# Forget-gate bias moved from broadcast bias tiles into the score matmul, with a shared causal mask tile

A Trainium2 kernel in raw Bass, reviewed for correctness before it was run.

## The reference

~~~python
import math
import jax, jax.numpy as jnp
from jax import lax
import numpy as np
D_MODEL = 1024
BATCH = 1
SEQ = 512
DEPTH = 2
N_MIXERS = 2
N_HEADS = 16
HEAD_DIM = D_MODEL // N_HEADS
ATTN_WIDTH = N_HEADS * HEAD_DIM
Q_BLOCK = 128
CONV_WIDTH = D_MODEL
CONV_TAPS = 3
PLE_DIM = 256
N_ATTN_LAYERS = (DEPTH + 1) // 2
N_CONV_LAYERS = DEPTH // 2
ATTN_IN_COLS = 4 * ATTN_WIDTH + N_HEADS
CONV_IN_COLS = 4 * CONV_WIDTH
RMS_EPS = 1e-6
kernel_name = "fox_shortconv_interleaved_hybrid"
def rmsnorm(x, g):
    xf = x.astype(jnp.float32)
    y = xf * lax.rsqrt(jnp.mean(xf * xf, axis=-1, keepdims=True) + RMS_EPS)
    return (y * g.astype(jnp.float32)).astype(x.dtype)
def fox_attention(q, k, v, log_f):
    b, s, h, dh = q.shape
    nb = s // Q_BLOCK
    scale = 1.0 / math.sqrt(dh)
    c = jnp.cumsum(log_f, axis=1)
    c_keys = jnp.transpose(c, (0, 2, 1))
    q_blocks = jnp.transpose(q.reshape(b, nb, Q_BLOCK, h, dh), (1, 0, 2, 3, 4))
    c_blocks = jnp.transpose(c.reshape(b, nb, Q_BLOCK, h), (1, 0, 3, 2))
    starts = jnp.arange(nb, dtype=jnp.int32) * Q_BLOCK
    k_pos = jnp.arange(s, dtype=jnp.int32)
    def one_block(args):
        qi, ci, start = args
        logits = jnp.einsum('bqhd,bkhd->bhqk', qi, k).astype(jnp.float32) * scale
        logits = logits + ci[..., :, None] - c_keys[:, :, None, :]
        q_pos = start + jnp.arange(Q_BLOCK, dtype=jnp.int32)
        causal = k_pos[None, :] <= q_pos[:, None]
        logits = jnp.where(causal[None, None], logits, -jnp.inf)
        probs = jax.nn.softmax(logits, axis=-1)
        return jnp.einsum('bhqk,bkhd->bqhd', probs.astype(v.dtype), v)
    out = lax.map(one_block, (q_blocks, c_blocks, starts))
    return jnp.transpose(out, (1, 0, 2, 3, 4)).reshape(b, s, h, dh)
def fox_mixer(h, w_in, b_f, w_out):
    b, s, _ = h.shape
    proj = h @ w_in
    q = proj[..., 0 * ATTN_WIDTH:1 * ATTN_WIDTH].reshape(b, s, N_HEADS, HEAD_DIM)
    k = proj[..., 1 * ATTN_WIDTH:2 * ATTN_WIDTH].reshape(b, s, N_HEADS, HEAD_DIM)
    v = proj[..., 2 * ATTN_WIDTH:3 * ATTN_WIDTH].reshape(b, s, N_HEADS, HEAD_DIM)
    z = proj[..., 3 * ATTN_WIDTH:4 * ATTN_WIDTH]
    f_logit = proj[..., 4 * ATTN_WIDTH:].astype(jnp.float32) + b_f.astype(jnp.float32)
    log_f = jax.nn.log_sigmoid(f_logit)
    o = fox_attention(q, k, v, log_f).reshape(b, s, ATTN_WIDTH)
    return (o * jax.nn.silu(z)) @ w_out
def causal_depthwise_conv(u, w):
    s = u.shape[1]
    u_pad = jnp.pad(u, ((0, 0), (CONV_TAPS - 1, 0), (0, 0)))
    y = u_pad[:, 0:s] * w[0]
    for tap in range(1, CONV_TAPS):
        y = y + u_pad[:, tap:tap + s] * w[tap]
    return y
def conv_mixer(h, w_in, conv_w, w_out):
    proj = h @ w_in
    gate_b = proj[..., 0 * CONV_WIDTH:1 * CONV_WIDTH]
    gate_c = proj[..., 1 * CONV_WIDTH:2 * CONV_WIDTH]
    h_in = proj[..., 2 * CONV_WIDTH:3 * CONV_WIDTH]
    z = proj[..., 3 * CONV_WIDTH:4 * CONV_WIDTH]
    y = gate_b * causal_depthwise_conv(gate_c * h_in, conv_w)
    return (y * jax.nn.silu(z)) @ w_out
def setup_inputs(seed: int = 0) -> dict:
    key = jax.random.key(seed)
    ks = jax.random.split(key, 16)
    f32 = jnp.float32
    d = D_MODEL
    x = jax.random.normal(ks[0], (BATCH, SEQ, d), f32)
    p = jax.random.normal(ks[1], (DEPTH, BATCH, SEQ, PLE_DIM), f32)
    attn_w_in = jax.random.normal(ks[2], (N_ATTN_LAYERS, d, ATTN_IN_COLS), f32) * d ** -0.5
    attn_b_f = jax.random.uniform(ks[3], (N_ATTN_LAYERS, N_HEADS), f32, 1.0, 4.0)
    attn_w_out = jax.random.normal(ks[4], (N_ATTN_LAYERS, ATTN_WIDTH, d), f32) * ATTN_WIDTH ** -0.5
    conv_w_in = jax.random.normal(ks[5], (N_CONV_LAYERS, d, CONV_IN_COLS), f32) * d ** -0.5
    conv_kernel = jax.random.normal(ks[6], (N_CONV_LAYERS, CONV_TAPS, CONV_WIDTH), f32) * CONV_TAPS ** -0.5
    conv_w_out = jax.random.normal(ks[7], (N_CONV_LAYERS, CONV_WIDTH, d), f32) * CONV_WIDTH ** -0.5
    norm_pre = 1.0 + 0.05 * jax.random.normal(ks[8], (DEPTH, d), f32)
    norm_post = 1.0 + 0.05 * jax.random.normal(ks[9], (DEPTH, d), f32)
    pe_norm = 1.0 + 0.05 * jax.random.normal(ks[10], (DEPTH, d), f32)
    pe_w_gate = jax.random.normal(ks[11], (DEPTH, d, d), f32) * d ** -0.5
    pe_w_proj = jax.random.normal(ks[12], (DEPTH, PLE_DIM, d), f32) * PLE_DIM ** -0.5
    return {"x": x, "p": p,
            "attn_w_in": attn_w_in, "attn_b_f": attn_b_f, "attn_w_out": attn_w_out,
            "conv_w_in": conv_w_in, "conv_kernel": conv_kernel, "conv_w_out": conv_w_out,
            "norm_pre": norm_pre, "norm_post": norm_post,
            "pe_norm": pe_norm, "pe_w_gate": pe_w_gate, "pe_w_proj": pe_w_proj}
def reference(x, p, attn_w_in, attn_b_f, attn_w_out, conv_w_in, conv_kernel, conv_w_out,
              norm_pre, norm_post, pe_norm, pe_w_gate, pe_w_proj):
    for i in range(DEPTH):
        h = rmsnorm(x, norm_pre[i])
        j = i // N_MIXERS
        if i % N_MIXERS == 0:
            y = fox_mixer(h, attn_w_in[j], attn_b_f[j], attn_w_out[j])
        else:
            y = conv_mixer(h, conv_w_in[j], conv_kernel[j], conv_w_out[j])
        x = x + rmsnorm(y, norm_post[i])
        gate = jax.nn.sigmoid(rmsnorm(x, pe_norm[i]) @ pe_w_gate[i])
        x = x + gate * (p[i] @ pe_w_proj[i])
    return x
_drawn_inputs = setup_inputs
def setup_inputs(seed=0):
    import zlib
    import numpy as np
    out = dict(_drawn_inputs(seed))
    spreads = {}
    factors = {'pe_norm': 5.23}
    for name, (base, spread) in spreads.items():
        noise = np.random.default_rng([zlib.crc32(name.encode()), seed]).standard_normal(out[name].shape)
        drawn = base * np.exp(spread * noise) if base else spread * noise
        out[name] = __import__('jax').numpy.asarray(drawn.astype(out[name].dtype))
    for name, factor in factors.items():
        out[name] = (out[name] * factor).astype(out[name].dtype)
    return out
~~~

## The kernel before

This version passed the check below.

Parts that the change does not touch are left out, as marked.

~~~python
from contextlib import ExitStack
import numpy as np
import concourse.bass as bass
from concourse import mybir
F32 = mybir.dt.float32
F32R = mybir.dt.float32r
ALU = mybir.AluOpType
ACT = mybir.ActivationFunctionType
P = 128
SEQ = 512
D = 1024
KT = D // P
TT = SEQ // P
HEADS = 16
DH = D // HEADS
PAIRS = HEADS // 2
PLE = 256
PLE_KT = PLE // P
TAPS = 3
EPS = 1e-6
MASKED = -1e30
RING = 4
RAW = 2
LOGIT_BUFS = 4
PT_STEP = (TT - 1) * P
PLE_STEPS = KT // 2
WIDE = 2
STEP_QKVZ = 0
TAIL_STEPS = 2 * (KT - 1) + PLE_STEPS
STEP_OUT = [STEP_QKVZ + 4 * PAIRS, STEP_QKVZ + 4 * PAIRS + TAIL_STEPS + 4 * KT]
STEP_PLE = [s + KT - 1 for s in STEP_OUT]
STEP_GATE = [s + PLE_STEPS for s in STEP_PLE]
STEP_CONV = STEP_OUT[0] + TAIL_STEPS
SLOT_QKVZ = 0
SLOT_OUT = [SLOT_QKVZ + 4 * PAIRS, SLOT_QKVZ + 4 * PAIRS + 6 * KT]
SLOT_GATE = [s + KT for s in SLOT_OUT]
SLOT_CONV = SLOT_GATE[0] + KT
SLOTS = SLOT_GATE[1] + KT
PLE_AFTER = [6, 8]
F_PART = 32
TR_BANKS = 3
SUM_IN_PSUM = 3
USE_V = 0
USE_T = -8
ACT_H = [0, 3 * KT]
ACT_U = [KT, 4 * KT]
ACT_G = [2 * KT, 5 * KT]
SCORE_AT = {0: 0, 1: 1, 2: 2, 3: 3, 6: 4, 7: 5, 8: 6, 9: 7}
TRANSPOSE_AT = {3: 0, 4: 1, 5: 2, 6: 3, 9: 4, 10: 5, 11: 6, 12: 7}
PV_AT = {8: 0, 13: 1}
SUM_AT = {9: 0, 14: 1}
WEIGHTS_AT = 2
V_AT = 14
GROUPS = 16
PLE_COPY_AT = {1: [0], 2: [1], 3: [3]}
PLE_COPY_BEHIND = {2: [2]}
P_AT = 4
NORM_AFTER = KT - 3
SUMS = {1: [0], 3: [2, 1], 5: [4]}
MEANS = {3: 3, 5: 4}
TURN_0_WEIGHTS = {5: [0], 8: [1], 14: [2, 3]}
WARM = 11
LO_TILES = 2
def wait(eng, sem, count):
    if not isinstance(count, int) or count > 0:
        eng.wait_ge(sem, count)
def stream(slot):
    return slot + sum(slot > s + after for s in SLOT_OUT for after in PLE_AFTER)
def ple_stream(l, k):
    return stream(SLOT_OUT[l] + PLE_AFTER[k]) + 1
def tile_step(first, m):
    return first + m - (m > WIDE)
def trunk(nc, xT_in, pT_in, weights, f_in, b_f_in, pre_in, post_in, pe_in, taps_in, outT):
    negc_dram = nc.dram_tensor("negc_scratch", [HEADS, SEQ], F32).ap()
    ctx = ExitStack()
    with ctx:
        def sb(name, shape, dt=F32, at=ctx):
            return at.enter_context(nc.sbuf_tensor(name, shape, dt))
        def sem(name):
            return ctx.enter_context(nc.semaphore(name))
        xT = sb("xT", [P, KT, SEQ])
        act_hi = [sb(f"act{i}_hi", [P, KT, SEQ], F32R) for i in range(2)]
        act_lo = [sb(f"act{i}_lo", [P, KT, SEQ], F32R) for i in range(2)]
        w_raw = [sb(f"w_raw{i}", [P, KT, P]) for i in range(RAW)]
        w_hi = [sb(f"w_hi{i}", [P, KT, P], F32R) for i in range(RING)]
        w_lo = [sb(f"w_lo{i}", [P, KT, P], F32R) for i in range(RING)]
        ident = sb("ident", [P, P])
        future = sb("future", [P, P])
        mean_f = sb("mean_f", [P, P])
        g_pre = sb("g_pre", [P, 2, KT])
        g_post = sb("g_post", [P, 2, KT])
        g_pe = sb("g_pe", [P, 2, KT])
        taps = sb("taps", [P, TAPS, KT])
        rs = sb("rs", [P, SEQ])
        b_f = sb("b_f", [HEADS, 1])
        gap = sb("gap", [P, LOGIT_BUFS])
        nmax = sb("nmax", [P, LOGIT_BUFS])
# ... lines 98 to 102 left out
        ln_ms = sb("ln_ms", [P, SEQ], at=norms)
        f_part = ExitStack()
        f_raw = sb("f_raw", [P, KT, F_PART], at=f_part)
        f_w = sb("f_w", [P, KT, 2 * F_PART], F32R, f_part)
        f_min = sb("f_min", [HEADS, SEQ], at=f_part)
        f_half = sb("f_half", [HEADS, SEQ], at=f_part)
        f_x = [sb(f"f_x{i}", [HEADS, SEQ], at=f_part) for i in range(2)]
        f_abs = sb("f_abs", [HEADS, SEQ], at=f_part)
        f_ln = sb("f_ln", [HEADS, SEQ], at=f_part)
        f_negc = f_abs
        x_sq = [sb(f"x_sq{k}", [P, SEQ], at=f_part) for k in range(KT)]
        f_part.close()
        late = ExitStack()
        conv = ExitStack()
        cv_c = sb("cv_c", [P, SEQ], at=conv)
        cv_w = sb("cv_w", [P, TAPS - 1 + SEQ], at=conv)
        cv_y = [sb(f"cv_y{i}", [P, SEQ], at=conv) for i in range(2)]
        cv_z = sb("cv_z", [P, SEQ], at=conv)
        cv_t = sb("cv_t", [P, SEQ], at=conv)
# ... lines 122 to 139 left out
        o_half = sb("o_half", [P, SEQ], at=attn)
        o_u = sb("o_u", [P, SEQ], at=attn)
        v_st = sb("v_st", [P, TT, 4 * DH], F32R, attn)
        scaled = [sb(f"scaled{i}", [P, SEQ], at=attn) for i in range(2)]
        z_tanh = sb("z_tanh", [P, SEQ], at=attn)
        z_silu = sb("z_silu", [P, SEQ], at=attn)
        q_hi = [[sb(f"q_hi{b}{h}", [P, SEQ], F32R, attn) for h in range(2)] for b in range(2)]
        q_lo = [[sb(f"q_lo{b}{h}", [P, SEQ], F32R, attn) for h in range(2)] for b in range(2)]
        k_st = [[sb(f"k_st{b}{h}", [P, SEQ], F32R, attn) for h in range(2)] for b in range(2)]
        bias = [sb(f"bias{h}", [P, TT, SEQ], at=attn) for h in range(2)]
        attn.close()
        ps_pj = [ctx.enter_context(nc.psum_tensor(f"ps_pj{i}", [P, SEQ], F32)) for i in range(2)]
        ps_sc = [ctx.enter_context(nc.psum_tensor(f"ps_sc{i}", [P, SEQ], F32)) for i in range(2)]
        ps_tr = [ctx.enter_context(nc.psum_tensor(f"ps_tr{i}", [P, SEQ], F32)) for i in range(TR_BANKS)]
        ps_o = ctx.enter_context(nc.psum_tensor("ps_o", [P, SEQ], F32))
        ps_wide = ps_tr[2]
        ps_ple = [ps_sc[0], ps_sc[1], ps_tr[0], ps_tr[1]]
        x_loaded = [sem(f"x_loaded{k}") for k in range(KT)]
        f_loaded = sem("f_loaded")
# ... lines 159 to 173 left out
        tr_free = [sem(f"tr_free{i}") for i in range(TR_BANKS)]
        consts = sem("consts")
        x_sq_act = sem("x_sq_act")
        x_sum = sem("x_sum")
        act_hi_done = sem("act_hi_done")
        act_ready = sem("act_ready")
        f_chain = sem("f_chain")
        f_act = sem("f_act")
        negc_stored = sem("negc_stored")
        bias_loaded = [sem(f"bias_loaded{h}") for h in range(2)]
        bias_ready = [sem(f"bias_ready{h}") for h in range(2)]
        q_hi_done = sem("q_hi_done")
        q_lo_done = sem("q_lo_done")
        k_hi_done = sem("k_hi_done")
        qk_ready = sem("qk_ready")
        v_hi_done = sem("v_hi_done")
        z_tanh_done = sem("z_tanh_done")
        sc_done = sem("sc_done")
        logit_ready = sem("logit_ready")
        exp_done = sem("exp_done")
# ... lines 194 to 217 left out
        block = ctx.enter_context(nc.Block())
        def count(c, per, m0, jj):
            return c + per * m0 + 2 * per * jj
        def halved(c, per, m0, jj):
# ... lines 222 to 234 left out
        def causal(pt, i):
            part = pt[:, i * P:i * P + PT_STEP * (i + 1)]
            return part.rearrange("p (k c) -> p k c", c=PT_STEP)[:, :, 0:P]
        @block.sync
        def _(sp):
            def load_slot(slot, place):
                wait(sp, w_ready, slot - RAW + 1)
                src = weights[bass.ds(slot, 1), :, :].rearrange("o p (k c) -> p (o k) c", c=P)
                sp.dma_start(w_raw[place % RAW][:], src).then_inc(w_loaded[place % RAW], 16)
            def load_bias(a, h):
                wait(sp, logit_ready, 8 * a - 8 + 4 * h + 4)
                for i in range(TT):
                    n = (i + 1) * P
                    row = negc_dram[bass.ds(2 * a + h, 1), 0:n]
                    sp.dma_start(bias[h][:, i, 0:n], row.to_broadcast([P, n])).then_inc(bias_loaded[h], 16)
            for k in range(KT):
                sp.dma_start(xT[:, k, :], xT_in[k]).then_inc(x_loaded[k], 16)
                if k == 0:
                    sp.dma_start(g_pre[:], pre_in).then_inc(g_loaded[0], 16)
                    sp.dma_start(f_raw[:], f_in).then_inc(f_loaded, 16)
            sp.dma_start(b_f[:], b_f_in).then_inc(g_loaded[1], 16)
            for slot in range(4):
                load_slot(slot, slot)
            sp.wait_ge(f_chain, 1)
            sp.dma_start(negc_dram, f_negc[:]).then_inc(negc_stored, 16)
            sp.wait_ge(negc_stored, 16)
            load_slot(4, 4)
            load_bias(0, 0)
            load_slot(5, 5)
            load_slot(6, 6)
            load_bias(0, 1)
            sp.dma_start(g_post[:], post_in).then_inc(g_loaded[2], 16)
            sp.dma_start(g_pe[:], pe_in).then_inc(g_loaded[3], 16)
            sp.dma_start(taps[:], taps_in).then_inc(g_loaded[4], 16)
            for slot in range(7, 10):
                load_slot(slot, slot)
            def turn(m):
                load_bias(m, 0)
                load_slot(6 + 4 * m, 6)
                load_slot(7 + 4 * m, 7)
                load_bias(m, 1)
                load_slot(8 + 4 * m, 8)
                load_slot(9 + 4 * m, 9)
            with sp.Fori(1, PAIRS) as m:
                turn(m)
            after = stream(SLOT_CONV) + RAW
            for slot in range(6 + 4 * PAIRS, after):
                load_slot(slot, slot)
                if slot == 7 + 4 * PAIRS:
                    sp.wait_ge(act_ready, ACT_U[0] + KT)
                    sp.dma_start(p_in[:], pT_in[0]).then_inc(p_loaded, 16)
            with sp.Fori(0, KT) as m:
                for j in range(4):
                    load_slot(4 * m + after + j, after + j)
            sp.wait_ge(p_ready, 1)
            sp.dma_start(p_in[:], pT_in[1]).then_inc(p_loaded, 16)
            for slot in range(after + 4 * KT, stream(SLOTS)):
                load_slot(slot, slot)
            for m in range(KT):
                for i, tokens in enumerate(parts(1, m)):
                    sp.wait_ge(x_new, 3 * KT + m + i + 1)
                    sp.dma_start(outT[m, :, tokens], xT[:, m, tokens]).then_inc(stored, 16)
            sp.wait_ge(stored, 16 * (KT + 1))
        @block.gpsimd
        def _(pool):
            nc.gpsimd.memset(ident[:], 0.0).then_inc(consts, 1)
            pool.wait_ge(consts, 1)
            nc.gpsimd.affine_select(out=ident[:], in_=ident[:], compare_op=ALU.not_equal, fill=1.0, base=0,
                                    pattern=[[-1, P]], channel_multiplier=1).then_inc(consts, 1)
            nc.gpsimd.memset(mean_f[:], 1.0 / D).then_inc(consts, 1)
            nc.gpsimd.memset(future[:], 0.0).then_inc(consts, 1)
            pool.wait_ge(consts, 4)
            nc.gpsimd.affine_select(out=future[:], in_=future[:], compare_op=ALU.is_ge, fill=MASKED, base=0,
                                    pattern=[[-1, P]], channel_multiplier=1).then_inc(consts, 1)
            pool.wait_ge(consts, 5)
            def weight_lo(slot, place):
                pool.wait_ge(w_hi_done, slot + stream(place) - place + 1)
                if place in [slot + 4 for slot in SLOT_GATE]:
                    pool.wait_ge(w_ready, stream(place))
                for k in range(0, KT, LO_TILES):
                    tiles = slice(k, k + LO_TILES)
                    last = nc.gpsimd.tensor_tensor(w_lo[place % RING][:, tiles], w_raw[stream(place) % RAW][:, tiles],
                                                   w_hi[place % RING][:, tiles], ALU.subtract)
                last.then_inc(w_ready, 1)
            def mask(a, h):
                pool.wait_ge(bias_loaded[h], 64 * a + 64)
                for i in range(TT):
                    diagonal = bias[h][:, i, i * P:(i + 1) * P]
                    nc.gpsimd.tensor_tensor(diagonal, diagonal, future[:], ALU.add).then_inc(bias_ready[h], 1)
            def turn(m):
                weight_lo(3 + 4 * m, 3)
                weight_lo(4 + 4 * m, 4)
                mask(m, 0)
                weight_lo(5 + 4 * m, 5)
                weight_lo(6 + 4 * m, 6)
                mask(m, 1)
            pool.wait_ge(f_hi_done, 1)
            nc.gpsimd.tensor_tensor(f_w[:, :, F_PART:2 * F_PART], f_raw[:], f_w[:, :, 0:F_PART], ALU.subtract
                                    ).then_inc(f_ready, 1)
            pool.wait_ge(act_ready, KT)
            for slot in range(3):
                weight_lo(slot, slot)
            with pool.Fori(0, PAIRS) as m:
                turn(m)
            weight_lo(SLOT_OUT[0] + 3, SLOT_OUT[0] + 3)
            def add_square(n):
                if n % KT > 0:
                    pool.wait_ge(sq_ready, n - n // KT)
                    pool.wait_ge(acc_done, n)
                    nc.gpsimd.tensor_tensor(acc[:], acc[:], sq[n % 2][:], ALU.add).then_inc(acc_done, 1)
            for l in range(2):
                for m in range(KT):
# ... lines 347 to 356 left out
        def _(act):
# ... lines 358 to 381 left out
            def norm_scale(n, out, power=-0.5):
                act.wait_ge(ms_done, n + 1)
                nc.scalar.activation(ln_ms[:], ps_o[:], ACT.Ln, bias=EPS).then_inc(ln_done, 1)
                act.wait_ge(ln_done, n + 1)
                nc.scalar.activation(out, ln_ms[:], ACT.Exp, scale=power).then_inc(rs_ready, 1)
            def norm_keep():
                nc.scalar.activation(rs[:], ln_ms[:], ACT.Exp, scale=-0.5).then_inc(rs_kept, 1)
            act.wait_ge(f_done, 1)
            nc.scalar.copy(f_half[:], ps_sc[0][F_PART:F_PART + HEADS, :]).then_inc(f_half_done, 1)
            norm_scale(0, rs[:])
            weight_hi(1, 1)
            act.wait_ge(g_loaded[1], 16)
            act.wait_ge(f_scaled, 1)
            nc.scalar.activation(f_abs[:], f_x[1][:], ACT.Abs, bias=b_f[:]).then_inc(f_act, 1)
            act.wait_ge(f_act, 1)
            nc.scalar.activation(f_ln[:], f_abs[:], ACT.Exp, scale=-1.0).then_inc(f_act, 1)
            act.wait_ge(f_act, 2)
            nc.scalar.activation(f_ln[:], f_ln[:], ACT.Ln, bias=1.0).then_inc(f_act, 1)
            nc.scalar.preload_act_table(ACT.Tanh)
            weight_hi(2, 2)
            def score_exp(u, m0, jj):
                act.wait_ge(logit_ready, count(u + 1 - 8, 8, m0, jj))
                b, n = u % LOGIT_BUFS, (u % TT + 1) * P
                nc.scalar.activation(logit[b][:, 0:n], logit[b][:, 0:n], ACT.Exp, scale=-1.0, bias=nmax[:, b:b + 1],
                                     accum_out=rsum[:, b:b + 1]).then_inc(exp_done, 1)
            def pt_round(u, m0, jj):
                n = USE_T + 9 * m0 + u
                act.wait_ge(tr_done, count(USE_T + u + 1, 9, m0, jj))
                if u % TT == 0:
                    wait(act, pv_done, count(u // TT - 2, 2, m0, jj))
                i = u % TT
                nc.scalar.copy(causal(pt_hi, i), ps_tr[n % TR_BANKS][:, 0:(i + 1) * P].rearrange("p (k c) -> p k c", c=P)
                               ).then_inc(pt_hi_done, 1)
            def head_half(h, m0, jj):
                act.wait_ge(pv_done, count(h - 1, 2, m0, jj))
                wait(act, o_free, count(h + 1 - 4, 2, m0, jj))
                own, other = slice(h * DH, h * DH + DH), slice(DH - h * DH, 2 * DH - h * DH)
                nc.scalar.copy(o_half[own, :], ps_o[other, :]).then_inc(o_half_done, 1)
            def turn(m0, jj, project, attend):
                m = m0 + 2 * jj
                b = m0 % 2
                s = STEP_QKVZ + 4 * m0
                for g in range(GROUPS):
# ... lines 425 to 432 left out
                    if g in (4, 5) and project:
                        h = g - 4
                        act.wait_ge(pj_free[s % 2], halved(STEP_QKVZ, 4, m0, jj) + 1)
                        for r in range(2):
                            last = nc.scalar.copy(q_hi[b][h][r * DH:r * DH + DH, :], scaled[0][h * DH:h * DH + DH, :])
                        last.then_inc(q_hi_done, 1)
                    if g == 8 and project:
                        act.wait_ge(pj_free[(s + 1) % 2], halved(STEP_QKVZ + 1, 4, m0, jj) + 1)
                        for h in range(2):
                            own = slice(h * DH, h * DH + DH)
                            last = nc.scalar.copy(k_st[b][h][own, :], scaled[1][own, :])
                        last.then_inc(k_hi_done, 1)
                    if g == WEIGHTS_AT and not project:
                        weight_hi(SLOT_OUT[0] + 3, SLOT_OUT[0] + 3)
# ... lines 447 to 472 left out
            def square(n, src):
# ... lines 474 to 479 left out
                else:
                    wait(act, acc_done, n - 1)
                    nc.scalar.activation(sq[n % 2][:], src, ACT.Square).then_inc(sq_ready, 1)
            for l in range(2):
# ... lines 484 to 487 left out
                for m in range(KT):
# ... lines 489 to 499 left out
                    if m != WIDE:
                        last.then_inc(pj_free[s % 2], 1)
                    if m < KT - 1:
                        weight_hi(SLOT_OUT[l] + m + 4, SLOT_OUT[l] + m + 4)
# ... lines 504 to 524 left out
                def gate_copy(m):
                    wait(act, g_scaled, (WIDE + 1) * l)
                    s = STEP_GATE[l] + m
                    act.wait_ge(pj_done, s + 1)
# ... lines 529 to 568 left out
                            weight_hi(4 * m + slot, slot)
                        sz = STEP_CONV + 3
                        act.wait_ge(pj_free[sz % 2], sz // 2 + 1 + 2 * m)
                        nc.scalar.activation(cv_t[:], cv_z[:], ACT.Tanh, scale=0.5).then_inc(cz_tanh, 1)
                        act.wait_ge(cv_self, 6 * m + 6)
                        nc.scalar.copy(act_hi[0][:, bass.ds(m, 1), :], cv_z[:].rearrange("p (o c) -> p o c", o=1)
                                       ).then_inc(act_hi_done, 1)
        @block.vector
        def _(dve):
            added = 0
            for k in range(KT):
                dve.wait_ge(act_hi_done, k + 1)
                nc.vector.scalar_tensor_tensor(act_lo[0][:, k, :], xT[:, k, :], g_pre[:, 0, k:k + 1],
                                               act_hi[0][:, k, :], ALU.mult, ALU.subtract
                                               ).then_inc(act_ready, 1)
                for other in SUMS.get(k, []):
                    dve.wait_ge(x_sq_act, k + 1)
                    wait(dve, x_sum, added)
                    nc.vector.tensor_tensor(x_sq[k][:], x_sq[other][:], x_sq[k][:], ALU.add).then_inc(x_sum, 1)
                    added += 1
            dve.wait_ge(f_half_done, 1)
            nc.vector.tensor_tensor(f_x[0][:], ps_sc[0][0:HEADS, :], f_half[:], ALU.add).then_inc(f_sum, 1)
            dve.wait_ge(rs_ready, 1)
            dve.wait_ge(f_sum, 1)
            nc.vector.tensor_tensor(f_x[1][:], f_x[0][:], rs[0:HEADS, :], ALU.mult).then_inc(f_scaled, 1)
            dve.wait_ge(g_loaded[1], 16)
            dve.wait_ge(f_scaled, 1)
            nc.vector.tensor_scalar(f_min[:], f_x[1][:], b_f[:], 0.0, ALU.add, ALU.min).then_inc(f_floor, 1)
            dve.wait_ge(f_floor, 1)
            dve.wait_ge(f_act, 3)
            nc.vector.tensor_tensor_scan(f_negc[:], f_ln[:], f_min[:], 0.0, ALU.add, ALU.subtract).then_inc(f_chain, 1)
            def score_logits(u, m0, jj):
                h, i, b, n = u // TT, u % TT, u % LOGIT_BUFS, (u % TT + 1) * P
                dve.wait_ge(sc_done, count(u + 1 - 8, 8, m0, jj))
                if i == 0:
                    dve.wait_ge(bias_ready[h], count(0, 4, m0, jj))
                if u >= LOGIT_BUFS:
                    dve.wait_ge(tr_done, count(USE_T + u - 4 + 1, 9, m0, jj))
                else:
                    wait(dve, tr_done, count(USE_T - 9 + u + 4 + 1, 9, m0, jj))
                nc.vector.memset(gap[:, b:b + 1], 0.0)
                nc.vector.tensor_tensor_reduce(out=logit[b][:, 0:n], in0=ps_sc[u % 2][:, 0:n], in1=bias[h][:, i, 0:n],
                                               scale=-1.0, scalar=3e38, op0=ALU.add, op1=ALU.min,
                                               accum_out=nmax[:, b:b + 1]).then_inc(logit_ready, 1)
            def normalise(u, m0, jj):
                b, n = u % LOGIT_BUFS, (u % TT + 1) * P
                dve.wait_ge(exp_done, count(u + 1 - 8, 8, m0, jj))
                nc.vector.reciprocal(rrec[:, b:b + 1], rsum[:, b:b + 1]).then_inc(rec_done, 1)
                dve.wait_ge(rec_done, count(u + 1 - 8, 8, m0, jj))
                nc.vector.tensor_scalar(logit[b][:, 0:n], logit[b][:, 0:n], rrec[:, b:b + 1], None, ALU.mult
                                        ).then_inc(prob_ready, 1)
            def pt_rest(u, m0, jj):
                n, i = USE_T + 9 * m0 + u, u % TT
                dve.wait_ge(pt_hi_done, count(u + 1 - 8, 8, m0, jj))
                nc.vector.tensor_tensor(causal(pt_lo, i), ps_tr[n % TR_BANKS][:, 0:(i + 1) * P].rearrange("p (k c) -> p k c", c=P),
                                        causal(pt_hi, i), ALU.subtract).then_inc(tr_free[n % TR_BANKS], 1)
            def head_sum(h, m0, jj):
                dve.wait_ge(o_half_done, count(h - 1, 2, m0, jj))
                own = slice(h * DH, h * DH + DH)
                nc.vector.tensor_tensor(o_u[own, :], ps_o[own, :], o_half[own, :], ALU.add).then_inc(o_free, 1)
            def turn(m0, jj, project, attend):
                m = m0 + 2 * jj
                b = m0 % 2
                s = STEP_QKVZ + 4 * m0
                def scale(j):
                    bank = (s + j) % 2
                    dve.wait_ge(pj_done, count(STEP_QKVZ + j + 1, 4, m0, jj))
                    nc.vector.scalar_tensor_tensor(scaled[j % 2][:], ps_pj[bank][:], DH ** -0.5 if j == 0 else 1.0,
                                                   rs[:], ALU.mult, ALU.mult).then_inc(pj_free[bank], 1)
                for g in range(GROUPS):
# ... lines 639 to 650 left out
                        normalise(SCORE_AT[g - 1], m0, jj)
                    if attend and g in TRANSPOSE_AT:
                        pt_rest(TRANSPOSE_AT[g], m0, jj)
                    if g == 2 and attend:
                        dve.wait_ge(z_tanh_done, m)
                        nc.vector.scalar_tensor_tensor(z_silu[:], z_tanh[:], 1.0, scaled[1][:], ALU.add, ALU.mult)
                    if g in (5, 6) and project:
                        h = g - 5
                        dve.wait_ge(q_hi_done, count(h + 1, 2, m0, jj))
                        for r in range(2):
                            part = slice(h * DH, h * DH + DH)
                            last = nc.vector.tensor_tensor(q_lo[b][h][r * DH:r * DH + DH, :], scaled[0][part, :],
                                                           q_hi[b][h][part, :], ALU.subtract)
                        if h == 1:
                            last.then_inc(q_lo_done, 1)
                    if g in (9, 10) and project:
                        h = g - 9
                        dve.wait_ge(k_hi_done, m + 1)
                        own, other = slice(h * DH, h * DH + DH), slice(DH - h * DH, 2 * DH - h * DH)
                        last = nc.vector.tensor_tensor(k_st[b][h][other, :], scaled[1][own, :],
                                                       k_st[b][h][own, :], ALU.subtract)
                        if h == 1:
                            last.then_inc(qk_ready, 1)
                    if attend and g - 1 in SUM_AT:
                        head_sum(SUM_AT[g - 1], m0, jj)
                    if attend and g == GROUPS - 1:
                        dve.wait_ge(o_free, count(0, 2, m0, jj))
                        nc.vector.scalar_tensor_tensor(o_u[:], o_u[:], 0.5, z_silu[:], ALU.mult, ALU.mult
                                                       ).then_inc(u_ready, 1)
                    if g == GROUPS - 1 and project:
# ... lines 681 to 684 left out
                        for h in range(2):
                            last = nc.vector.tensor_tensor(dst[:, :, h, 1 - h, :], src[:, :, h, :],
                                                           dst[:, :, h, h, :], ALU.subtract)
                        last.then_inc(tr_free[n % TR_BANKS], 1)
                    if attend and g == GROUPS - 1:
                        dve.wait_ge(act_hi_done, m + KT)
                        tile = bass.ds(m - 1, 1)
                        nc.vector.tensor_tensor(act_lo[1][:, tile, :], o_u[:].rearrange("p (o c) -> p o c", o=1),
                                                act_hi[1][:, tile, :], ALU.subtract).then_inc(act_ready, 1)
            turn(0, 0, True, False)
            turn(1, 0, True, True)
# ... lines 696 to 700 left out
            def add_square(n):
                if n % KT > 0:
# ... lines 703 to 705 left out
                    out = acc if n % KT == KT - 1 else total
                    nc.vector.tensor_tensor(out[:], total[:], sq[n % 2][:], ALU.add).then_inc(acc_done, 1)
            def chain(ins):
                ins.then_inc(v_self, 1)
                chained[0] += 1
                return chained[0]
            for l in range(2):
                a_g, a_h = (act_hi[l], act_lo[l]), (act_hi[1 - l], act_lo[1 - l])
                def weight_lo(position, lo, hi):
                    dve.wait_ge(w_hi_done, position + 1)
                    dve.wait_ge(w_ready, position)
                    raw = w_raw[position % RAW][:].rearrange("p k c -> p (k c)")
                    nc.vector.tensor_tensor(lo, raw, hi, ALU.subtract).then_inc(w_ready, 1)
                def slot_lo(slot):
                    lo, hi = (w[slot % RING][:].rearrange("p k c -> p (k c)") for w in (w_lo, w_hi))
# ... lines 721 to 723 left out
                for m in range(KT):
# ... lines 725 to 730 left out
                    if m == P_AT:
                        dve.wait_ge(p_hi_done, l + 1)
                        nc.vector.tensor_tensor(p_lo[:], p_in[:], p_hi[:], ALU.subtract).then_inc(p_ready, 1)
                slot_lo(SLOT_GATE[l] + 3)
                dve.wait_ge(rs_ready, 3 * l + 2)
                links = {}
                for m in range(-1, KT + 1):
                    if 0 <= m < KT:
                        dve.wait_ge(v_self, links[m])
                        nc.vector.tensor_tensor(xT[:, m, :], xT[:, m, :], t_a[m % 2][:], ALU.add).then_inc(x_new, 1)
                    if m > 0:
                        dve.wait_ge(act_hi_done, ACT_G[l] + m)
# ... lines 743 to 772 left out
                for m in range(KT):
# ... lines 774 to 781 left out
                    for i, tokens in enumerate(parts(l, m)):
# ... lines 783 to 788 left out
                        nc.vector.scalar_tensor_tensor(xT[:, m, tokens], gated[:, tokens], 0.5, xT[:, m, tokens],
                                                       ALU.mult, ALU.add).then_inc(x_new, 1)
                gate_rest(KT - 2)
                gate_rest(KT - 1)
# ... lines 793 to 798 left out
                with dve.Fori(0, KT) as m:
# ... lines 800 to 811 left out
                    nc.vector.scalar_tensor_tensor(cv_y[1][:], cv_w[:, 1:1 + SEQ], taps[:, 1, bass.ds(m, 1)],
                                                   cv_y[0][:], ALU.mult, ALU.add).then_inc(cv_self, 1)
                    dve.wait_ge(cv_self, 6 * m + 2)
                    nc.vector.scalar_tensor_tensor(cv_y[0][:], cv_w[:, 0:SEQ], taps[:, 0, bass.ds(m, 1)],
                                                   cv_y[1][:], ALU.mult, ALU.add).then_inc(cv_self, 1)
                    dve.wait_ge(cv_self, 6 * m + 3)
                    dve.wait_ge(pj_done, 4 * m + s[2] + 1)
# ... lines 819 to 833 left out
                    nc.vector.tensor_tensor(act_lo[0][:, tile, :], cv_z[:].rearrange("p (o c) -> p o c", o=1),
                                            act_hi[0][:, tile, :], ALU.subtract).then_inc(act_ready, 1)
        @block.tensor
        def _(pe):
            def products(bank, place, a, ks, first, last, w=None, tokens=slice(0, SEQ)):
                for k in ks:
                    w_h = w_hi[place % RING][:, k, :] if w is None else w[k][0]
# ... lines 841 to 847 left out
            def transposes(n, tiles):
                for t, tile in enumerate(tiles):
                    last = nc.tensor.transpose(ps_tr[n % TR_BANKS][:, t * P:(t + 1) * P], tile, ident[:])
                last.then_inc(tr_done, 1)
            def norm_mean(n):
                pe.wait_ge(acc_done, KT * n)
                nc.tensor.matmul(ps_o[:], mean_f[:], acc[:], start=True, stop=True).then_inc(ms_done, 1)
            pe.wait_ge(consts, 3)
            for _ in range(WARM):
                nc.tensor.matmul(ps_tr[1][:, 0:P], mean_f[:], mean_f[:], start=True, stop=True)
# ... lines 858 to 883 left out
            def turn(m0, jj, project, attend):
                b = m0 % 2
                for g in range(GROUPS):
                    j = g // 4
                    s = STEP_QKVZ + 4 * m0 + j
                    if attend and g in TRANSPOSE_AT:
                        u = TRANSPOSE_AT[g]
                        pe.wait_ge(prob_ready, count(u + 1 - 8, 8, m0, jj))
                        wait(pe, tr_free[(USE_T + u) % TR_BANKS], tr_uses(USE_T + u, m0, jj))
                        transposes(USE_T + u, [logit[u % LOGIT_BUFS][:, k * P:(k + 1) * P] for k in range(u % TT + 1)])
                    if g == V_AT and project:
                        sv = STEP_QKVZ + 4 * m0 + 2
                        pe.wait_ge(pj_free[sv % 2], halved(STEP_QKVZ + 2, 4, m0, jj) + 1)
                        wait(pe, tr_free[USE_V % TR_BANKS], tr_uses(USE_V, m0, jj))
                        transposes(USE_V, [scaled[0][:, t * P:(t + 1) * P] for t in range(TT)])
                    if attend and g in SCORE_AT:
                        u = SCORE_AT[g]
                        h, i = u // TT, u % TT
                        if g == 0:
                            pe.wait_ge(qk_ready, count(0, 1, m0, jj))
                        if m0 == 1 and g == 0:
                            pe.wait_ge(f_sum, 1)
                        wait(pe, logit_ready, count(u - 8 - 1, 8, m0, jj))
                        queries, keys = slice(i * P, (i + 1) * P), slice(0, (i + 1) * P)
                        nc.tensor.matmul(ps_sc[u % 2][:, keys], q_hi[1 - b][h][:, queries], k_st[1 - b][h][:, keys],
                                         start=True, stop=False)
                        nc.tensor.matmul(ps_sc[u % 2][:, keys], q_lo[1 - b][h][:, queries], k_st[1 - b][h][:, keys],
                                         start=False, stop=True).then_inc(sc_done, 1)
                    if project and (m0 > 0 or j >= 2):
                        if g % 4 == 0:
                            pe.wait_ge(w_ready, count(SLOT_QKVZ + j + 1, 4, m0, jj))
                            wait(pe, pj_free[s % 2], halved(STEP_QKVZ + j, 4, m0, jj))
                        k = 2 * (g % 4)
                        end = products(ps_pj[s % 2], s, act0, [k, k + 1], 0, KT - 1)
                        if g % 4 == 3:
                            end.then_inc(pj_done, 1)
# ... lines 920 to 928 left out
                    if attend and g in PV_AT:
                        h = PV_AT[g]
                        n = USE_T + 4 * h + 3
                        pe.wait_ge(tr_free[n % TR_BANKS], tr_uses(n, m0, jj) + 1)
                        wait(pe, o_free, count(h - 2, 2, m0, jj))
                        for k in range(TT):
                            cols = slice(k * PT_STEP + k * P, k * PT_STEP + SEQ)
                            v = v_st[:, k, h * P:(h + 1) * P]
                            nc.tensor.matmul(ps_o[:, k * P:SEQ], v, pt_hi[:, cols], start=k == 0, stop=False)
                            last = nc.tensor.matmul(ps_o[:, k * P:SEQ], v, pt_lo[:, cols], start=False,
                                                    stop=k == TT - 1)
                        last.then_inc(pv_done, 1)
            turn(0, 0, True, False)
            turn(1, 0, True, True)
# ... lines 943 to 946 left out
            def weights_ready(slot, more=0):
                pe.wait_ge(w_ready, stream(slot) + 1 + more)
            def step(s, slot, a, tiles, tokens_in_turn=(slice(0, SEQ),), between={}):
                weights_ready(slot)
                for i, tokens in enumerate(tokens_in_turn):
# ... lines 952 to 1032 left out
def kernel(**inputs):
# ... lines 1034 to 1052 left out
    args = [nc.dram_tensor(name, v.shape, mybir.dt.from_np(v.dtype), kind="ExternalInput").ap()
            for name, v in arrays.items()]
    out = nc.dram_tensor("out_0", (KT, P, SEQ), F32, kind="ExternalOutput").ap()
# ... lines 1056 to 1059 left out
~~~

## The change

The change stops broadcasting each head's negated cumulative log-forget row over 128 partitions and stops masking it on GpSimd. The row is split into two float32r parts, stored to DRAM, and loaded as two extra contraction rows of a new `k_neg` tile. Matching rows of ones in `q_lo` let the second score matmul add the bias in PSUM. One constant `mask` tile then supplies the causal term for every query block, which removes the bias tiles, their DMA traffic and the per-head mask work.

~~~diff
--- before.py
+++ after.py
@@ -70,9 +70,9 @@
     return stream(SLOT_OUT[l] + PLE_AFTER[k]) + 1
 def tile_step(first, m):
     return first + m - (m > WIDE)
 def trunk(nc, xT_in, pT_in, weights, f_in, b_f_in, pre_in, post_in, pe_in, taps_in, outT):
-    negc_dram = nc.dram_tensor("negc_scratch", [HEADS, SEQ], F32).ap()
+    negc_dram = nc.dram_tensor("negc_scratch", [HEADS, 2, SEQ], F32).ap()
     ctx = ExitStack()
     with ctx:
         def sb(name, shape, dt=F32, at=ctx):
             return at.enter_context(nc.sbuf_tensor(name, shape, dt))
@@ -84,9 +84,9 @@
         w_raw = [sb(f"w_raw{i}", [P, KT, P]) for i in range(RAW)]
         w_hi = [sb(f"w_hi{i}", [P, KT, P], F32R) for i in range(RING)]
         w_lo = [sb(f"w_lo{i}", [P, KT, P], F32R) for i in range(RING)]
         ident = sb("ident", [P, P])
-        future = sb("future", [P, P])
+        mask = sb("mask", [P, SEQ])
         mean_f = sb("mean_f", [P, P])
         g_pre = sb("g_pre", [P, 2, KT])
         g_post = sb("g_post", [P, 2, KT])
         g_pe = sb("g_pe", [P, 2, KT])
@@ -108,9 +108,9 @@
         f_half = sb("f_half", [HEADS, SEQ], at=f_part)
         f_x = [sb(f"f_x{i}", [HEADS, SEQ], at=f_part) for i in range(2)]
         f_abs = sb("f_abs", [HEADS, SEQ], at=f_part)
         f_ln = sb("f_ln", [HEADS, SEQ], at=f_part)
-        f_negc = f_abs
+        f_negc = sb("f_negc", [HEADS, 2, SEQ], F32R, f_part)
         x_sq = [sb(f"x_sq{k}", [P, SEQ], at=f_part) for k in range(KT)]
         f_part.close()
         late = ExitStack()
         conv = ExitStack()
@@ -145,9 +145,9 @@
         z_silu = sb("z_silu", [P, SEQ], at=attn)
         q_hi = [[sb(f"q_hi{b}{h}", [P, SEQ], F32R, attn) for h in range(2)] for b in range(2)]
         q_lo = [[sb(f"q_lo{b}{h}", [P, SEQ], F32R, attn) for h in range(2)] for b in range(2)]
         k_st = [[sb(f"k_st{b}{h}", [P, SEQ], F32R, attn) for h in range(2)] for b in range(2)]
-        bias = [sb(f"bias{h}", [P, TT, SEQ], at=attn) for h in range(2)]
+        k_neg = [[sb(f"k_neg{b}{h}", [P, SEQ], F32R, attn) for h in range(2)] for b in range(2)]
         attn.close()
         ps_pj = [ctx.enter_context(nc.psum_tensor(f"ps_pj{i}", [P, SEQ], F32)) for i in range(2)]
         ps_sc = [ctx.enter_context(nc.psum_tensor(f"ps_sc{i}", [P, SEQ], F32)) for i in range(2)]
         ps_tr = [ctx.enter_context(nc.psum_tensor(f"ps_tr{i}", [P, SEQ], F32)) for i in range(TR_BANKS)]
@@ -179,10 +179,11 @@
         act_ready = sem("act_ready")
         f_chain = sem("f_chain")
         f_act = sem("f_act")
         negc_stored = sem("negc_stored")
-        bias_loaded = [sem(f"bias_loaded{h}") for h in range(2)]
-        bias_ready = [sem(f"bias_ready{h}") for h in range(2)]
+        negc_split = sem("negc_split")
+        negc_loaded = [[sem(f"negc_loaded{b}{h}") for h in range(2)] for b in range(2)]
+        ones_set = sem("ones_set")
         q_hi_done = sem("q_hi_done")
         q_lo_done = sem("q_lo_done")
         k_hi_done = sem("k_hi_done")
         qk_ready = sem("qk_ready")
@@ -240,44 +241,43 @@
             def load_slot(slot, place):
                 wait(sp, w_ready, slot - RAW + 1)
                 src = weights[bass.ds(slot, 1), :, :].rearrange("o p (k c) -> p (o k) c", c=P)
                 sp.dma_start(w_raw[place % RAW][:], src).then_inc(w_loaded[place % RAW], 16)
-            def load_bias(a, h):
-                wait(sp, logit_ready, 8 * a - 8 + 4 * h + 4)
-                for i in range(TT):
-                    n = (i + 1) * P
-                    row = negc_dram[bass.ds(2 * a + h, 1), 0:n]
-                    sp.dma_start(bias[h][:, i, 0:n], row.to_broadcast([P, n])).then_inc(bias_loaded[h], 16)
+            def load_negc(a0, jj, h):
+                wait(sp, sc_done, count(4 * h + 4 - 16, 8, a0, jj))
+                row = negc_dram[bass.ds(2 * (a0 + 2 * jj) + h, 1), :, :].rearrange("o t s -> (o t) s")
+                sp.dma_start(k_neg[a0 % 2][h][DH:DH + 2, :].bitcast(F32), row).then_inc(negc_loaded[a0 % 2][h], 16)
             for k in range(KT):
                 sp.dma_start(xT[:, k, :], xT_in[k]).then_inc(x_loaded[k], 16)
                 if k == 0:
                     sp.dma_start(g_pre[:], pre_in).then_inc(g_loaded[0], 16)
                     sp.dma_start(f_raw[:], f_in).then_inc(f_loaded, 16)
             sp.dma_start(b_f[:], b_f_in).then_inc(g_loaded[1], 16)
             for slot in range(4):
                 load_slot(slot, slot)
-            sp.wait_ge(f_chain, 1)
-            sp.dma_start(negc_dram, f_negc[:]).then_inc(negc_stored, 16)
+            sp.wait_ge(negc_split, 2)
+            sp.dma_start(negc_dram, f_negc[:].bitcast(F32)).then_inc(negc_stored, 16)
             sp.wait_ge(negc_stored, 16)
             load_slot(4, 4)
-            load_bias(0, 0)
+            load_negc(0, 0, 0)
+            load_negc(0, 0, 1)
             load_slot(5, 5)
             load_slot(6, 6)
-            load_bias(0, 1)
             sp.dma_start(g_post[:], post_in).then_inc(g_loaded[2], 16)
             sp.dma_start(g_pe[:], pe_in).then_inc(g_loaded[3], 16)
             sp.dma_start(taps[:], taps_in).then_inc(g_loaded[4], 16)
             for slot in range(7, 10):
                 load_slot(slot, slot)
-            def turn(m):
-                load_bias(m, 0)
-                load_slot(6 + 4 * m, 6)
-                load_slot(7 + 4 * m, 7)
-                load_bias(m, 1)
-                load_slot(8 + 4 * m, 8)
-                load_slot(9 + 4 * m, 9)
-            with sp.Fori(1, PAIRS) as m:
-                turn(m)
+            def turn(m0, jj):
+                m = m0 + 2 * jj
+                load_negc(m0, jj, 0)
+                load_negc(m0, jj, 1)
+                for j in range(6, 10):
+                    load_slot(j + 4 * m, j)
+            turn(1, 0)
+            with sp.Fori(0, (PAIRS - 2) // 2) as jj:
+                turn(2, jj)
+                turn(3, jj)
             after = stream(SLOT_CONV) + RAW
             for slot in range(6 + 4 * PAIRS, after):
                 load_slot(slot, slot)
                 if slot == 7 + 4 * PAIRS:
@@ -301,13 +301,13 @@
             pool.wait_ge(consts, 1)
             nc.gpsimd.affine_select(out=ident[:], in_=ident[:], compare_op=ALU.not_equal, fill=1.0, base=0,
                                     pattern=[[-1, P]], channel_multiplier=1).then_inc(consts, 1)
             nc.gpsimd.memset(mean_f[:], 1.0 / D).then_inc(consts, 1)
-            nc.gpsimd.memset(future[:], 0.0).then_inc(consts, 1)
+            nc.gpsimd.memset(mask[:], 0.0).then_inc(consts, 1)
             pool.wait_ge(consts, 4)
-            nc.gpsimd.affine_select(out=future[:], in_=future[:], compare_op=ALU.is_ge, fill=MASKED, base=0,
+            own = mask[:, SEQ - P:SEQ]
+            nc.gpsimd.affine_select(out=own, in_=own, compare_op=ALU.is_ge, fill=MASKED, base=0,
                                     pattern=[[-1, P]], channel_multiplier=1).then_inc(consts, 1)
-            pool.wait_ge(consts, 5)
             def weight_lo(slot, place):
                 pool.wait_ge(w_hi_done, slot + stream(place) - place + 1)
                 if place in [slot + 4 for slot in SLOT_GATE]:
                     pool.wait_ge(w_ready, stream(place))
@@ -315,20 +315,11 @@
                     tiles = slice(k, k + LO_TILES)
                     last = nc.gpsimd.tensor_tensor(w_lo[place % RING][:, tiles], w_raw[stream(place) % RAW][:, tiles],
                                                    w_hi[place % RING][:, tiles], ALU.subtract)
                 last.then_inc(w_ready, 1)
-            def mask(a, h):
-                pool.wait_ge(bias_loaded[h], 64 * a + 64)
-                for i in range(TT):
-                    diagonal = bias[h][:, i, i * P:(i + 1) * P]
-                    nc.gpsimd.tensor_tensor(diagonal, diagonal, future[:], ALU.add).then_inc(bias_ready[h], 1)
             def turn(m):
-                weight_lo(3 + 4 * m, 3)
-                weight_lo(4 + 4 * m, 4)
-                mask(m, 0)
-                weight_lo(5 + 4 * m, 5)
-                weight_lo(6 + 4 * m, 6)
-                mask(m, 1)
+                for j in range(3, 7):
+                    weight_lo(j + 4 * m, j)
             pool.wait_ge(f_hi_done, 1)
             nc.gpsimd.tensor_tensor(f_w[:, :, F_PART:2 * F_PART], f_raw[:], f_w[:, :, 0:F_PART], ALU.subtract
                                     ).then_inc(f_ready, 1)
             pool.wait_ge(act_ready, KT)
@@ -574,8 +565,11 @@
                         nc.scalar.copy(act_hi[0][:, bass.ds(m, 1), :], cv_z[:].rearrange("p (o c) -> p o c", o=1)
                                        ).then_inc(act_hi_done, 1)
         @block.vector
         def _(dve):
+            for b in range(2):
+                for h in range(2):
+                    nc.vector.memset(q_lo[b][h][DH:DH + 2, :].bitcast(F32), 1.0).then_inc(ones_set, 1)
             added = 0
             for k in range(KT):
                 dve.wait_ge(act_hi_done, k + 1)
                 nc.vector.scalar_tensor_tensor(act_lo[0][:, k, :], xT[:, k, :], g_pre[:, 0, k:k + 1],
@@ -595,20 +589,24 @@
             dve.wait_ge(f_scaled, 1)
             nc.vector.tensor_scalar(f_min[:], f_x[1][:], b_f[:], 0.0, ALU.add, ALU.min).then_inc(f_floor, 1)
             dve.wait_ge(f_floor, 1)
             dve.wait_ge(f_act, 3)
-            nc.vector.tensor_tensor_scan(f_negc[:], f_ln[:], f_min[:], 0.0, ALU.add, ALU.subtract).then_inc(f_chain, 1)
+            nc.vector.tensor_tensor_scan(f_abs[:], f_ln[:], f_min[:], 0.0, ALU.add, ALU.subtract).then_inc(f_chain, 1)
+            dve.wait_ge(f_chain, 1)
+            nc.vector.tensor_copy(f_negc[:, 0, :], f_abs[:]).then_inc(negc_split, 1)
+            dve.wait_ge(negc_split, 1)
+            nc.vector.tensor_tensor(f_negc[:, 1, :], f_abs[:], f_negc[:, 0, :], ALU.subtract).then_inc(negc_split, 1)
             def score_logits(u, m0, jj):
                 h, i, b, n = u // TT, u % TT, u % LOGIT_BUFS, (u % TT + 1) * P
                 dve.wait_ge(sc_done, count(u + 1 - 8, 8, m0, jj))
-                if i == 0:
-                    dve.wait_ge(bias_ready[h], count(0, 4, m0, jj))
+                if m0 == 1 and u == 0:
+                    dve.wait_ge(consts, 5)
                 if u >= LOGIT_BUFS:
                     dve.wait_ge(tr_done, count(USE_T + u - 4 + 1, 9, m0, jj))
                 else:
                     wait(dve, tr_done, count(USE_T - 9 + u + 4 + 1, 9, m0, jj))
                 nc.vector.memset(gap[:, b:b + 1], 0.0)
-                nc.vector.tensor_tensor_reduce(out=logit[b][:, 0:n], in0=ps_sc[u % 2][:, 0:n], in1=bias[h][:, i, 0:n],
+                nc.vector.tensor_tensor_reduce(out=logit[b][:, 0:n], in0=ps_sc[u % 2][:, 0:n], in1=mask[:, SEQ - n:SEQ],
                                                scale=-1.0, scalar=3e38, op0=ALU.add, op1=ALU.min,
                                                accum_out=nmax[:, b:b + 1]).then_inc(logit_ready, 1)
             def normalise(u, m0, jj):
                 b, n = u % LOGIT_BUFS, (u % TT + 1) * P
@@ -656,18 +654,18 @@
                         nc.vector.scalar_tensor_tensor(z_silu[:], z_tanh[:], 1.0, scaled[1][:], ALU.add, ALU.mult)
                     if g in (5, 6) and project:
                         h = g - 5
                         dve.wait_ge(q_hi_done, count(h + 1, 2, m0, jj))
-                        for r in range(2):
-                            part = slice(h * DH, h * DH + DH)
-                            last = nc.vector.tensor_tensor(q_lo[b][h][r * DH:r * DH + DH, :], scaled[0][part, :],
-                                                           q_hi[b][h][part, :], ALU.subtract)
+                        part = slice(h * DH, h * DH + DH)
+                        last = nc.vector.tensor_tensor(q_lo[b][h][0:DH, :], scaled[0][part, :], q_hi[b][h][part, :],
+                                                       ALU.subtract)
                         if h == 1:
                             last.then_inc(q_lo_done, 1)
                     if g in (9, 10) and project:
                         h = g - 9
                         dve.wait_ge(k_hi_done, m + 1)
                         own, other = slice(h * DH, h * DH + DH), slice(DH - h * DH, 2 * DH - h * DH)
+                        nc.vector.tensor_copy(k_neg[b][h][0:DH, :], k_st[b][h][own, :])
                         last = nc.vector.tensor_tensor(k_st[b][h][other, :], scaled[1][own, :],
                                                        k_st[b][h][own, :], ALU.subtract)
                         if h == 1:
                             last.then_inc(qk_ready, 1)
@@ -902,13 +900,17 @@
                         if g == 0:
                             pe.wait_ge(qk_ready, count(0, 1, m0, jj))
                         if m0 == 1 and g == 0:
                             pe.wait_ge(f_sum, 1)
+                            pe.wait_ge(ones_set, 4)
+                        if i == 0:
+                            pe.wait_ge(negc_loaded[1 - b][h], 16 * ((m0 + 1) // 2) + 16 * jj)
                         wait(pe, logit_ready, count(u - 8 - 1, 8, m0, jj))
                         queries, keys = slice(i * P, (i + 1) * P), slice(0, (i + 1) * P)
                         nc.tensor.matmul(ps_sc[u % 2][:, keys], q_hi[1 - b][h][:, queries], k_st[1 - b][h][:, keys],
                                          start=True, stop=False)
-                        nc.tensor.matmul(ps_sc[u % 2][:, keys], q_lo[1 - b][h][:, queries], k_st[1 - b][h][:, keys],
+                        nc.tensor.matmul(ps_sc[u % 2][:, keys], q_lo[1 - b][h][0:DH + 2, queries],
+                                         k_neg[1 - b][h][0:DH + 2, keys],
                                          start=False, stop=True).then_inc(sc_done, 1)
                     if project and (m0 > 0 or j >= 2):
                         if g % 4 == 0:
                             pe.wait_ge(w_ready, count(SLOT_QKVZ + j + 1, 4, m0, jj))
~~~

## The check

The check is the build for the chip, then a run in the instruction-level simulator with its race detector on. The run must end, and the outputs must be finite and agree with the reference within bounds. The ways it can end:

A. it passes
B. a data race: two accesses to the same memory (SBUF, PSUM or DRAM) that nothing orders, a PSUM bank conflict among them
C. a semaphore race: a wait that different increments can meet, or an increment or clear that is not ordered with a wait and can change what the wait sees
D. deadlock or hang: instructions wait on each other for ever, whether the build finds the cycle, the simulator stops, or the run times out
E. NaN or inf turns up in an output or on the way
F. wrong values: finite, but they differ from the reference by more than the check allows
G. a read of memory that was never written or still holds another tile's data, or an access out of bounds
H. the build refuses the kernel: no space, an operand or instruction that the hardware rules do not allow, or a check of the builder such as low-precision accumulation
I. the chip stops the program with an error

## The review, before the run

**Bias loads.** `load_negc` writes rows 64:66 of `k_neg[a % 2][h]`.
- The earlier reader is the scoring of pair a-2, whose head h ends at `sc_done` = 8(a-2)+4h+4. The wait `count(4 * h + 4 - 16, 8, a0, jj)` is exactly that.
- For pairs 0 and 1 it is zero or negative and is skipped. Neither buffer has been used yet.
- PE waits for `16 * ((m0 + 1) // 2) + 16 * jj`. Turn 1 needs 16, turn 2 needs 16, turn 3 needs 32. A closing turn with m0 = 8 needs 64, which is the four loads of pairs 1, 3, 5 and 7.
- Each parity and head has its own semaphore. The next load on it waits for scores that themselves waited for the previous load, so two loads never share a count.

**SP order and deadlock.**
- Slots 4..9 load in the prologue. Turns 1, then (2, 3) over three trips, load 10..37, and 38 follows as before.
- Turn m blocks on at most `sc_done` 8(m-1), which is reached in PE turn m-1. Slots up to 4m+5 are already queued by then.
- PE turn a+1 needs pair a's row. SP reaches that load once slot 4a+3 is ready, which PE's own j=3 projection in turn a already required. No cycle.

**`k_neg` rows 0:64.** DVE copies them after `k_hi_done`, and the later subtract's `qk_ready` covers the copy in engine order. The old reader, pair m-2, was passed when DVE waited on `sc_done` in turn m-1.

**`q_lo`.** Rows 0:64 are rewritten each turn. Rows 64:66 are set once and PE waits `ones_set` 4. The matmul reads only `0:DH + 2` on both sides, so unwritten rows 66:128 are never read.

**Aliasing.** `f_part` and `attn` share addresses, and the ones are written at kernel start.
- With the new 4096-byte `f_negc`, `f_part` is 35840 bytes. `norms` seems to hold about 8 KiB beneath it, so it would end near 44032.
- If `logit` (8192) and two `pt` tiles (7680 each) open `attn`, as the hidden lines suggest, `q_lo` starts at 48128 and `k_neg` at 64512. Both are clear of it.
- `x_sq` now lies over `v_st`, `scaled`, the z tiles and part of `q_hi`. Their first writes all follow `rs_ready` or `ms_done`, after the last `x_sq` read.
- `f_negc` lies over later attention tiles. Those are written only after scores that waited for `negc_loaded`, hence after `negc_stored`.

**Mask.** `mask[:, SEQ - n:SEQ]` puts the triangular block on the last 128 of n columns, which is the diagonal block for every i. DVE waits `consts` 5 before its first use, and exactly five increments exist.

**Split chain.** The scan, the rounding copy and the subtract are each separated by a wait. SP waits `negc_split` 2 before storing and `negc_stored` 16 before reading back. `rearrange("o t s -> (o t) s")` gives [2, 512], matching the destination.

**Numerics.** The q_lo·k_lo product is dropped, a second-order term. The bias reaches perhaps 200, and two float32r parts should leave an error near 1e-5. The sign still yields −c for each key, and masked entries still go to exp(−1e30).

**Space.** Two 8 KiB bias tiles go and four 2 KiB tiles come. With 1.5 KiB more for the mask, the attention peak falls.

**Least trust.** The new rows of `q_lo` and `k_neg` are float32r matmul operands written through `.bitcast(F32)`, by memset and by DMA.
- For the DMA the view is needed: the Trainium skill's "DMA: Bandwidth & Descriptors" says a float32r destination always casts, and casting belongs to the GpSimd queue.
- The values are already rounded: 1.0, and the two parts DVE wrote as float32r. The arithmetic is sound.
- A build rule that every producer of a float32r operand must write float32r would refuse it. No visible line shows this pattern built before.
- The hidden layout lines are the second concern, because a different order could put the ones under `x_sq`.

Chances: A 0.66, B 0.05, C 0.01, D 0.03, E 0.01, F 0.04, G 0.02, H 0.17, I 0.01.
Forecast: A

## The result

The version passed the check.

## An earlier try

An earlier version of this change failed with a semaphore race:

~~~text
SemaphoreRace: SP (I-90) increments semaphore 143:negc_loaded1 from 16 to 32 and is not ordered after PE (I-2712)'s wait for it >= 16, which can be met by SP (I-75) (incremented it to 16) and also by this update: on hardware the wait may pass after either.
~~~

From that version to this one:

~~~diff
--- before.py
+++ after.py
@@ -175,19 +175,19 @@
         consts = sem("consts")
         x_sq_act = sem("x_sq_act")
         x_sum = sem("x_sum")
         act_hi_done = sem("act_hi_done")
         act_ready = sem("act_ready")
         f_chain = sem("f_chain")
         f_act = sem("f_act")
         negc_stored = sem("negc_stored")
         negc_split = sem("negc_split")
-        negc_loaded = [sem(f"negc_loaded{h}") for h in range(2)]
+        negc_loaded = [[sem(f"negc_loaded{b}{h}") for h in range(2)] for b in range(2)]
         ones_set = sem("ones_set")
         q_hi_done = sem("q_hi_done")
         q_lo_done = sem("q_lo_done")
         k_hi_done = sem("k_hi_done")
         qk_ready = sem("qk_ready")
         v_hi_done = sem("v_hi_done")
         z_tanh_done = sem("z_tanh_done")
         sc_done = sem("sc_done")
         logit_ready = sem("logit_ready")
@@ -239,19 +239,19 @@
         @block.sync
         def _(sp):
             def load_slot(slot, place):
                 wait(sp, w_ready, slot - RAW + 1)
                 src = weights[bass.ds(slot, 1), :, :].rearrange("o p (k c) -> p (o k) c", c=P)
                 sp.dma_start(w_raw[place % RAW][:], src).then_inc(w_loaded[place % RAW], 16)
             def load_negc(a0, jj, h):
                 wait(sp, sc_done, count(4 * h + 4 - 16, 8, a0, jj))
                 row = negc_dram[bass.ds(2 * (a0 + 2 * jj) + h, 1), :, :].rearrange("o t s -> (o t) s")
-                sp.dma_start(k_neg[a0 % 2][h][DH:DH + 2, :].bitcast(F32), row).then_inc(negc_loaded[h], 16)
+                sp.dma_start(k_neg[a0 % 2][h][DH:DH + 2, :].bitcast(F32), row).then_inc(negc_loaded[a0 % 2][h], 16)
             for k in range(KT):
                 sp.dma_start(xT[:, k, :], xT_in[k]).then_inc(x_loaded[k], 16)
                 if k == 0:
                     sp.dma_start(g_pre[:], pre_in).then_inc(g_loaded[0], 16)
                     sp.dma_start(f_raw[:], f_in).then_inc(f_loaded, 16)
             sp.dma_start(b_f[:], b_f_in).then_inc(g_loaded[1], 16)
             for slot in range(4):
                 load_slot(slot, slot)
             sp.wait_ge(negc_split, 2)
@@ -897,19 +897,19 @@
                     if attend and g in SCORE_AT:
                         u = SCORE_AT[g]
                         h, i = u // TT, u % TT
                         if g == 0:
                             pe.wait_ge(qk_ready, count(0, 1, m0, jj))
                         if m0 == 1 and g == 0:
                             pe.wait_ge(f_sum, 1)
                             pe.wait_ge(ones_set, 4)
                         if i == 0:
-                            pe.wait_ge(negc_loaded[h], count(0, 16, m0, jj))
+                            pe.wait_ge(negc_loaded[1 - b][h], 16 * ((m0 + 1) // 2) + 16 * jj)
                         wait(pe, logit_ready, count(u - 8 - 1, 8, m0, jj))
                         queries, keys = slice(i * P, (i + 1) * P), slice(0, (i + 1) * P)
                         nc.tensor.matmul(ps_sc[u % 2][:, keys], q_hi[1 - b][h][:, queries], k_st[1 - b][h][:, keys],
                                          start=True, stop=False)
                         nc.tensor.matmul(ps_sc[u % 2][:, keys], q_lo[1 - b][h][0:DH + 2, queries],
                                          k_neg[1 - b][h][0:DH + 2, keys],
                                          start=False, stop=True).then_inc(sc_done, 1)
                     if project and (m0 > 0 or j >= 2):
                         if g % 4 == 0:
~~~

## Why

**Load counts.** The earlier try decides this point. It kept one semaphore per head, and the detector refused the second load's increment of `negc_loaded1` "from 16 to 32" against a PE wait for 16.

- Both loads are found by counting. For pair 0, `count(4 * h + 4 - 16, 8, a0, jj)` with h = 1 is 8 - 16 = -8. For pair 1 it is -8 + 8 = 0. `wait` skips both values.
- Nothing therefore held the pair 1 load until PE had consumed the count from pair 0, and either increment could have met the wait.
- The buffers themselves were already separate by parity. Only the count was shared.
- For later pairs the guard on the load of pair a names the scores of pair a-2, so by itself it would not have ordered that load after PE's wait for pair a-1 either.

The passing version uses `negc_loaded[a0 % 2][h]`. The next load on the semaphore of pair a is that of pair a+2, and it waits for `sc_done` 4h + 4 - 16 + 8(a + 2) = 8a + 4h + 4. That is the last score of head h in pair a. PE issues those scores after its own `negc_loaded` wait, so the next increment comes after the wait.

**Wait values.** PE uses `16 * ((m0 + 1) // 2) + 16 * jj`.
- Turn 1 reads pair 0 and needs 16.
- For m0 = 2 the pair is 1 + 2jj. Its semaphore has had jj + 1 loads, which is 16 + 16jj.
- For m0 = 3 the pair is 2 + 2jj, with jj + 2 loads, which is 32 + 16jj.

Keeping the old `count(0, 16, m0, jj)` with the new semaphores would ask for 32 in turn 2, where the semaphore can hold only 16 until those scores finish. By this count it would hang (not run).

**The ones rows.** DVE sets `q_lo[b][h][DH:DH + 2, :]` once. They survive because the per-turn write is now `q_lo[b][h][0:DH, :]`. The old loop over `r` also wrote rows 64:128 and would have replaced the ones (not run). PE waits `ones_set` 4 before the first score.

**Contraction range.** Both operands stop at `0:DH + 2`. No visible line writes rows 66:128 of either tile, so a full-height slice would have read rows that nothing shown fills for that tile (not run).

**`k_neg` rows 0:64.** DVE copies them before the `k_st` subtract that carries `qk_ready`. The previous readers finished when DVE waited for all eight `sc_done` counts in the turn before.

**Split and store.** The scan, copy and subtract are separated by `f_chain` 1 and `negc_split` 1. SP waits `negc_split` 2 before the store and `negc_stored` 16 before it reads the scratch back.

**Mask.** `mask[:, SEQ - n:SEQ]` ends in the triangular block, which falls on the diagonal block for every n. DVE waits `consts` 5 first, which is all five increments.

**Values.** The row keeps its sign, so each key still receives -c. It is carried in two float32r parts. The only lost product is `q_lo` with the low part of k. The run stayed within the bounds.

**Build.** The memset and the DMA through `.bitcast(F32)` into float32r tiles were accepted.

**Not settled.** The start addresses of `q_lo`, `k_neg` and `f_negc` depend on lines left out. The pass shows no conflict between the early writes and `f_part`, but not by what margin. The actual numerical error is not shown either.

## On a chip

The pass leaves open whether float32r products on silicon keep the two-part bias as exactly as the simulator does; nothing shown settles that. The order of the loads has firmer support: the Trainium skill's "DMA: Bandwidth & Descriptors" says that two DMAs in flight on one semaphore can fill each other's count, and the code now orders each further load on a `negc_loaded` semaphore after PE's wait for the one before.

## The review in hindsight

The forecast was right. The deciding step was "Each parity and head has its own semaphore. The next load on it waits for scores that themselves waited for the previous load, so two loads never share a count." The earlier try failed exactly where that statement is false, so the review closed the real danger with the right argument. It also noted that the waits for pairs 0 and 1 are skipped, which left the two loads in the earlier try's message unordered against PE's wait.

It named the `.bitcast(F32)` writes as the place of least trust and gave H 0.17; the build accepted them. That doubt was reasonable, since no visible line showed the pattern built before.

One weakness is the aliasing paragraph. Offsets such as 48128 and 64512 rest on a guessed order of hidden tiles. The review marked them as a guess, but they were a plausible layout and not a proof. The run, not those numbers, shows no conflict for the early ones.

## What to carry to other kernels

When DMAs for alternating buffers are issued ahead, give each buffer its own semaphore, even if the buffers themselves never collide. Work out the guard of the first two loads with numbers: a guard that is zero or negative orders nothing, and two loads on one semaphore can then share a count. Check the later loads too: a guard on the scores of two pairs back does not by itself order a load after the wait for the load just before it. After splitting a semaphore by parity, derive the wait values again from the number of loads on each one, including the loop trips.
